# A change to a kernel

A Trainium2 kernel in raw Bass. Each change is traced through the code before it is run; then its result is given, and at the end why.

## The inputs

From the reference program:

~~~python
D_MODEL = 1024
BATCH = 1
SEQ = 512
DEPTH = 2
PLE_DIM = 256
EPS = 1e-6
BLOCK = 128
SB_HEADS = 8
SB_DIM = 64
SB_WIDTH = SB_HEADS * SB_DIM
HG_HEADS = 4
HG_DK = 128
HG_DV = 128
HG_QK = HG_HEADS * HG_DK
HG_V = HG_HEADS * HG_DV
HG_CHUNK = 64
AB_SPLITS = [SB_WIDTH] * 3 + [HG_QK] * 2 + [HG_V] * 2
AB_IN = sum(AB_SPLITS)
AB_OUT = SB_WIDTH + HG_V
SW_HEADS = 16
SW_KV_HEADS = 4
SW_DIM = 64
SW_GROUP = SW_HEADS // SW_KV_HEADS
WINDOW = 128
C_IN = (SW_HEADS + 2 * SW_KV_HEADS) * SW_DIM
C_OUT = SW_HEADS * SW_DIM
N_BUCKETS = 32
MAX_DISTANCE = 128
D_FF = 2816
CONV_W = 3
N_EVEN = (DEPTH + 1) // 2
N_ODD = DEPTH // 2
DEPTH_2 = 1
CHUNK = 64
Q_BLOCK = 128
DIFF_HEADS = 8
DIFF_DH = 64
DIFF_W = DIFF_HEADS * 2 * DIFF_DH
CH_HEADS = 8
CH_DH = 64
CH_W = CH_HEADS * CH_DH
CH_LEFT = 8
REL_CLIP = 128
PEER_HEADS = 8
PEER_NKEYS = 128
PEER_NEXP = PEER_NKEYS * PEER_NKEYS
PEER_DKEY = 128
PEER_TOPK = 16
PEER_BLOCK = 128
IN_COLS = sum(IN_SIZES)
_drawn_inputs = setup_inputs
def setup_inputs(seed=0):
    out = dict(first_inputs(seed))
    for name, value in second_inputs(seed + 1).items():
        if name != "x":
            out[name + "_2"] = value
    return out
def setup_inputs(seed=0):
    import zlib
    import numpy as np
    out = dict(_drawn_inputs(seed))
    spreads = {}
    factors = {'mix_norm': 3.307,
     'hg_out_norm': 5.742,
     'q_norm': 8.0,
     'k_norm': 8.0,
     'sinks': 8.0,
     'ffn_norm': 3.113,
     'ffn_conv_b': 3.078,
     'ple_norm': 8.0,
     'norm1_w_2': 6.333,
     'b_gate_2': 8.0,
     'diff_lq1_2': 8.0,
     'diff_lk1_2': 5.402,
     'diff_lq2_2': 4.599,
     'diff_lk2_2': 3.41,
     'diff_subln_w_2': 8.0,
     'chunk_rel_bias_2': 8.0,
     'norm2_w_2': 8.0,
     'peer_wq_2': 6.434,
     'peer_keys_2': 6.447,
     'peer_u_2': 7.09,
     'peer_v_2': 6.433,
     'final_norm_w_2': 2.782}
    for name, (base, spread) in spreads.items():
        noise = np.random.default_rng([zlib.crc32(name.encode()), seed]).standard_normal(out[name].shape)
        drawn = base * np.exp(spread * noise) if base else spread * noise
        out[name] = __import__('jax').numpy.asarray(drawn.astype(out[name].dtype))
    for name, factor in factors.items():
        out[name] = (out[name] * factor).astype(out[name].dtype)
    return out
~~~

## The kernel

This version passes the check below. Parts that the changes do not touch are left out, as marked.

~~~python
import math
from contextlib import ExitStack, contextmanager
import numpy as np
import concourse.bass as bass
import concourse.mybir as mybir
F32 = mybir.dt.float32
F32R = mybir.dt.float32r
U32 = mybir.dt.uint32
I32 = mybir.dt.int32
ACT = mybir.ActivationFunctionType
ALU = mybir.AluOpType
AX = mybir.AxisListType
P = 128
TOKENS = 512
BLOCKS = TOKENS // P
DENSE_BLOCKS = BLOCKS - 1
DENSE = DENSE_BLOCKS * P
# ... lines 18 to 30 left out
BUCKETS, WINDOW, MAX_DISTANCE = 32, 128, 128
# ... lines 32 to 38 left out
NEG = -1e30
CONST_WIDTHS = dict(ident=P, ones=P, neg_tri=P, neg_ones=P, neg_mask=P, strict=P, head_pair=P, iota=P,
                    distance=TOKENS, slopes=DIFF_HEADS, eps=1)
# ... lines 42 to 46 left out
def offsets(widths):
    at, out = 0, {}
    for name, width in widths.items():
# ... lines 50 to 54 left out
def t5_bucket(distance):
    exact = BUCKETS // 2
    large = exact + (np.log(np.maximum(distance, exact) / exact) / math.log(MAX_DISTANCE / exact)
                     * (BUCKETS - exact)).astype(np.int32)
    return np.where(distance < exact, np.maximum(distance, 0), np.minimum(large, BUCKETS - 1))
def constants():
    row, col = np.arange(P)[:, None], np.arange(P)[None, :]
    c = {}
    c["ident"] = row == col
# ... lines 64 to 70 stand in the diff
    y = np.arange(TOKENS)[None, :]
    c["distance"] = np.where((row < 64) & (y >= 448), 1e32, np.abs(row + 384 - y))
    levels = [((row // (2 * m)) == (col // (2 * m))) & (row % (2 * m) < m) & (col % (2 * m) >= m)
              for m in (64, 32, 16, 8, 4, 2, 1)]
    masks = np.concatenate(levels + [row == col], axis=1)
    c["slopes"] = np.broadcast_to(np.exp2(-8.0 * np.arange(1, 9) / DIFF_HEADS), (P, DIFF_HEADS))
    c["eps"] = np.full((P, 1), EPS)
    u = np.arange(2 * WINDOW + P - 1)[None, :]
    distance = 2 * WINDOW - 1 - u
    band = (distance >= 0) & (distance < WINDOW)
    buckets = np.where(row < BUCKETS, (t5_bucket(distance) == row) & band,
                       np.where((row == BUCKETS) & ~band, NEG, 0.0))
    resident = np.concatenate([np.broadcast_to(c[n], (P, w)).astype(np.float32)
                               for n, w in CONST_WIDTHS.items()], axis=1)
    return resident, masks.astype(np.float32), buckets.astype(np.float32)
# ... lines 86 to 88 left out
class Split:
    def __init__(self, memory, tiles, low=None):
        self.memory, self.tiles = memory, tiles
        self.low_memory = cut(memory, tiles * TOKENS, tiles * TOKENS) if low is None else low
# ... lines 93 to 96 left out
    def high(self, n):
        return cut(self.memory, n * TOKENS, TOKENS)
    def low(self, n):
        return cut(self.low_memory, n * TOKENS, TOKENS)
    def __call__(self, n):
        return self.high(n), self.low(n)
def cut(ap, start, size):
    return ap[:, bass.ds(start, size)]
# ... lines 105 to 114 left out
KB = 1024
X_AT = 14 * KB
B_AT = X_AT + 32 * KB
HN_AT = B_AT + 56 * KB
SMALL_AT = HN_AT + 32 * KB
def split_product(k, out, left, right, start, stop):
    for n, (a, b) in enumerate(((0, 0), (1, 0), (0, 1))):
        last = k.nc.tensor.matmul(out, left[a], right[b], start=start and n == 0, stop=stop and n == 2,
                                  skip_group_check=True)
# ... lines 124 to 126 left out
class Core:
    def __init__(self, nc, ctx, dram):
        self.nc, self.ctx, self.dram = nc, ctx, dram
        self.period = None
        self.h = self.sbuf("residual", [P, D_TILES * TOKENS])
# ... lines 132 to 138 left out
        self.banks = ctx.enter_context(nc.psum_tensor("banks", [P, 8, 512], F32))
        self.raw_in = [self.sem(f"weights_raw_in_{i}") for i in range(RING)]
        self.high_made = self.sem("weights_high_made")
        self.weights_ready = [self.sem(f"weights_split_{i}") for i in range(RING)]
        self.weights_used = [self.sem(f"weights_used_{i}") for i in range(RING)]
        self.meetings = self.sem("meetings")
        self.held = self.sem("held")
        self.filled = self.sem("dense_filled")
        self.freed = {"vector": self.sem("dense_freed_vector"), "scalar": self.sem("dense_freed_scalar")}
        self.x_high, self.x_low, self.squared, self.summed, self.inverted = (
            self.sem(s) for s in ("operand_high", "operand_low", "squared", "squares_summed", "norm_inverted"))
# ... lines 150 to 156 left out
    def scope(self, at=None):
        before = self.pointer
        if at is not None:
            self.pointer = at
        yield
        self.pointer = before
    def take(self, columns, dtype=F32):
        self.named += 1
        at = self.arena + self.pointer
        self.pointer += (4 * columns + 31) // 32 * 32
        return self.nc.alloc_sbuf_tensor_at(f"memory_{self.named}", [P, columns], dtype, offset=at)[:, :]
    def take_split(self, tiles):
        return Split(self.take(2 * tiles * TOKENS, F32R), tiles)
    def reserve(self, name, count):
        before = self.counts.get(name, 0)
        self.counts[name] = before + count
        return before
    def sem(self, name):
        if self.period is None:
            return self.ctx.enter_context(self.nc.semaphore(name))
        self.period_sems.append(self.period.enter_context(self.nc.semaphore(name)))
        return self.period_sems[-1]
# ... lines 179 to 182 left out
    def sem_from_one(self, name):
        self.from_one.append(self.sem(name))
        return self.from_one[-1]
    def plan(self, periods):
        stages, before = [], []
# ... lines 188 to 200 left out
    def opening(cleared, from_one):
        def tensor(pe):
            for sem in cleared:
                pe.sem_clear(sem)
            for sem in from_one:
                pe.sem_inc(sem, 1)
        return tensor
    def const(self, name):
        at, width = CONST_AT[name]
        return self.consts[:, at:at + width]
    def column(self, name, index=None):
        at, width = COLUMN_AT[name]
# ... lines 213 to 216 left out
        at = place * 2 * SLOT + n * P
# ... lines 218 to 241 left out
        self.memory = k.banks[:, index, :]
        self.before = k.users.get(index)
# ... lines 244 to 258 left out
        self.memory, self.before, self.free = k.banks[:, index, :], k.users.get(index), free
# ... lines 260 to 264 left out
    def __init__(self, k, memory, tiles, low=None):
# ... lines 266 to 279 left out
        begun, last = split_product(k, bank.memory, weight(k, pe, first + kk), operand(kk), kk == 0, kk == ktiles - 1)
# ... lines 281 to 283 left out
class Norm:
    def __init__(self, k, gain, memory, common, by_token=False):
        self.k, self.gain, self.memory, self.by_token = k, gain, memory, by_token
# ... lines 287 to 297 left out
    def scalar_tile(self, act, n):
        k = self.k
        h = cut(k.h, n * 512, 512)
        k.nc.scalar.activation(self.out.high(n), h, ACT.Copy, scale=k.column(self.gain, n)).then_inc(k.x_high, 1)
# ... lines 302 to 316 left out
    def tensor_sums(self, pe):
# ... lines 318 to 320 left out
        k.nc.tensor.matmul(self.sum_bank.memory, k.const("ones"), self.total, start=True,
                           stop=True).then_inc(k.filled, 1)
        if self.by_token:
            self.token_bank.await_free(pe)
            for b in range(BLOCKS):
                mm = k.nc.tensor.matmul(self.token_bank.memory[:, b:b + 1], self.total[:, b * P:(b + 1) * P],
                                        k.const("ones")[:, 0:1], start=True, stop=True, skip_group_check=True)
            mm.then_inc(k.filled, 1)
    def scalar_root(self, act):
        k = self.k
        self.sum_bank.await_filled(act)
        k.nc.scalar.activation(self.deviation, self.sum_bank.memory, ACT.Sqrt, bias=k.const("eps"),
                               scale=1.0 / D_MODEL).then_inc(k.freed["scalar"], 1)
        if self.by_token:
            self.token_bank.await_filled(act)
            k.nc.scalar.activation(self.token_deviation, self.token_bank.memory[:, 0:BLOCKS], ACT.Sqrt,
                                   bias=k.const("eps"), scale=1.0 / D_MODEL).then_inc(k.freed["scalar"], 1)
# ... lines 338 to 345 left out
class Common:
    def __init__(self, k):
# ... lines 348 to 350 left out
        with k.scope(at=SMALL_AT):
# ... lines 352 to 358 left out
def first_norm(k, normed, await_columns, await_input, await_consts):
    normed.begin()
    with k.scope(at=B_AT):
# ... lines 362 to 364 left out
    def scalar(act):
# ... lines 366 to 368 left out
        for n in range(D_TILES):
            await_input(act, n)
            a.activation(normed.out.high(n), tile(n), ACT.Copy, scale=k.column(normed.gain, n)).then_inc(k.x_high, 1)
# ... lines 372 to 388 left out
def normed_heads(k, normed, tiles, evacuate, parts, width, value_of, meet=False):
# ... lines 390 to 398 left out
    def tensor(pe):
# ... lines 400 to 404 left out
        for part in range(parts):
            for k0 in range(0, D_TILES, group):
# ... lines 407 to 410 left out
                for b in range(BLOCKS):
                    if k0 == 0:
                        value_banks[part][b].await_free(pe)
                    for kk in range(k0, k0 + group):
                        begun, mm = split_product(
# ... lines 416 to 419 left out
                    if k0 + group == D_TILES:
                        mm.then_inc(k.filled, 1)
# ... lines 422 to 426 left out
    def scalar(act):
        normed.scalar_root(act)
        for part in range(parts):
            for b in range(BLOCKS):
                value_banks[part][b].await_filled(act)
                k.nc.scalar.activation(value_of(part, b), value_banks[part][b].memory[:, 0:width], ACT.Copy,
# ... lines 433 to 457 left out
def feed_forward(k, layer, common, normed, after_norm):
    act_in = Operand(k, k.take(2 * FF_TILES * TOKENS, F32R), FF_TILES)
# ... lines 460 to 519 left out
    def scalar(act):
# ... lines 521 to 533 left out
        def high(s):
            act.wait_ge(multiplied, pairs_before + s + 1)
            a.activation(act_in.high(s), banks[s][1].memory, ACT.Copy).then_inc(k.x_high, 1)
# ... lines 537 to 545 left out
def layer_embedding(k, layer, common, normed, after_norm):
    source = common.embedding
    split = Operand(k, k.take(2 * PLE_TILES * TOKENS, F32R), PLE_TILES)
    scaled, gated, mixed = (k.lasting("ple_" + s) for s in ("scaled", "gated", "mixed"))
    before = layer * D_TILES
# ... lines 551 to 591 left out
    def scalar(act):
        a = k.nc.scalar
        act.wait_ge(common.embedding_in, 16 * (layer + 1))
        for n in range(PLE_TILES):
            a.activation(split.high(n), cut(source, n * 512, 512), ACT.Copy).then_inc(k.x_high, 1)
# ... lines 597 to 610 left out
class BiasRows:
    STORES = 2
    def __init__(self, k):
        self.k = k
        with k.scope(at=X_AT + 16 * KB):
            self.buckets, self.rows = k.take(BUCKET_ROWS), k.take(BUCKET_ROWS)
            self.table, self.chunk_rows = k.take(2 * REL_CLIP + 1), k.take(TOKENS + P - 1)
        self.loaded, self.built, self.written = (k.lasting("bias_" + s) for s in ("loaded", "built", "written"))
    def reserve(self):
        self.bank = Bank(self.k, "vector")
# ... lines 621 to 631 left out
    def vector(self, dve):
        k, v, chunk_rows, table = self.k, self.k.nc.vector, self.chunk_rows, self.table
        flat = TOKENS - 1 - REL_CLIP
# ... lines 635 to 637 left out
        v.tensor_scalar(chunk_rows[:, flat:], table[:, 0:TOKENS + P - 1 - flat], -1.0, None,
# ... lines 639 to 642 left out
    def store(self, act, n):
        k = self.k
        if n == 0:
            act.wait_ge(self.built, 2)
            rows, heads, width, to = self.chunk_rows, CH_HEADS, TOKENS + P - 1, k.dram["chunk_rows"]
# ... lines 648 to 657 left out
def opening_layer(k, common, hn, after_norm):
    LEVELS, PERIOD, STICK_AT, LAST = 7, 8, 9, 40
    BANDS = (0, 1, 3, 2)
    BAND_AT, BAND_SIZE = {0: 0, 1: 512, 3: 896, 2: 1024}, {j: TOKENS - P * j for j in range(BLOCKS)}
# ... lines 662 to 667 left out
        return [k.take(512, dtype) for _ in range(count)]
    with k.scope(at=X_AT):
        values_b, values_a = units(BLOCKS), units(BLOCKS)
        part, softplus, behind_0, behind_1, odd_queries = (k.take(n) for n in (1280, 1280, 256, 128, 512))
    with k.scope(at=B_AT):
        queries_a, keys_a, queries_b, keep, decay, forget = (units(4) for _ in range(6))
        k_turned, to_end, from_start, states = units(4)
    gathered, gated, squares, silu_gate = k_turned, to_end, from_start, decay
    difference, scores = forget[0:2], forget[2:4]
# ... lines 677 to 682 stand in the diff
    zero, one, inverse, share, lower, rest, chunk_decay, sums, factor = (columns(4) for _ in range(9))
    class Mixed(Operand):
        def high(self, n):
            return (stick_high if n % 2 else head_high)[n // 2]
        def low(self, n):
            return (stick_low if n % 2 else head_low)[n // 2]
    mixed = Mixed(k, stick_high[0], D_TILES, stick_low[0])
    (lower_made, sigmoids, adjusted, logged_f, scanned, silu_q, cleared,
     subtracted, exped, parts, crossed, merged, turned_k, k_copied, decayed, updated, states_made, attended, squared,
     sized, rooted, inverted_o, gathered_up, turned_out, gated_up, silu_g) = (k.sem("head_" + s) for s in (
# ... lines 693 to 695 left out
    (scored, absolute, exp_neg, log1p, summed, exponents, weighted, applied, half_high, half_low) = (
        k.sem("stick_" + s) for s in ("scored", "absolute", "exp_neg", "log1p", "softplus", "exponents", "weights",
                                      "applied", "half_high", "half_low"))
    behind_made, halves_cleared = k.sem("stick_behind"), k.sem("stick_halves_cleared")
    masks_in = k.sem("level_masks_in")
# ... lines 701 to 721 left out
    def stick_at(t):
        h, v = divmod(t - STICK_AT, 4)
# ... lines 724 to 752 left out
    def band_bank(j):
        at = BAND_AT[j]
        return cut(stick_banks[at // 512].memory, at % 512, BAND_SIZE[j])
# ... lines 756 to 764 left out
    def tensor(pe):
        mm = k.nc.tensor.matmul
# ... lines 767 to 813 left out
        def cross(kind, i, level):
            bank = await_cross_bank(use_of[kind, i, level])
            if kind == "level":
# ... lines 817 to 823 left out
                for c in range(BLOCKS):
                    t = slice(c * P, (c + 1) * P)
                    last = mm(bank[:, t], left[:, t], right[:, t], start=True, stop=True)
                last.then_inc(crossed, 1)
            elif kind == "turn":
                pe.wait_ge(decayed, 2 * i + 1)
                for c in range(BLOCKS - 1):
                    t = slice(c * P, (c + 1) * P)
                    last = k.nc.tensor.transpose(bank[:, t], to_end[:, t], k.const("ident"))
                last.then_inc(turned_k, 1)
            else:
# ... lines 835 to 837 left out
                for c in range(BLOCKS - 1):
                    t = slice(c * P, (c + 1) * P)
                    last = mm(bank[:, t], k_turned[:, t], cut(values_b[c], i * P, P), start=True, stop=True)
                last.then_inc(updated, 1)
        def attend(i):
# ... lines 843 to 849 left out
            for c in range(BLOCKS):
                t = slice(c * P, (c + 1) * P)
                last = mm(out_bank.memory[:, t], scores[i % 2][:, t], cut(values_b[c], i * P, P), start=True,
                          stop=c == 0, skip_group_check=True)
                if c:
                    last = mm(out_bank.memory[:, t], from_start[:, t], cut(states, (c - 1) * P, P), start=False,
                              stop=True, skip_group_check=True)
            last.then_inc(attended, 1)
        def turn_out(i):
            pe.wait_ge(gathered_up, i + 1)
            for c in range(BLOCKS):
                t = slice(c * P, (c + 1) * P)
                last = k.nc.tensor.transpose(out_bank.memory[:, t], gathered[:, t], k.const("ident"))
            last.then_inc(turned_out, 1)
        def stick_scores(h):
            pair = h // 2
# ... lines 866 to 871 stand in the diff
                dense[3 * pair - 1].await_read(pe)
            if h == 0:
                for bank in stick_banks:
                    bank.await_free(pe)
            elif h % 2:
                pe.wait_ge(half_low, pair + 1)
            else:
                pe.wait_ge(k.x_low, mixed.made_before + 2 * pair)
            pe.wait_ge(weighted, 3 * h)
# ... lines 881 to 887 stand in the diff
        def stick_triangles(h):
            pe.wait_ge(summed, 3 * h + 3)
            for j in BANDS:
                mm(band_bank(j), k.const("neg_tri"), band(softplus, j), start=False, stop=j == 3,
                   skip_group_check=True)
        def stick_ones(h):
            pe.wait_ge(behind_made, 3 * h + 3)
            for j in (0, 1, 2):
                last = mm(cut(band_bank(j), P, P), k.const("neg_ones"), cut(band(softplus, j + 1), 0, P), start=False,
                          stop=j == 2, skip_group_check=True)
                if j < 2:
                    last = mm(cut(band_bank(j), 2 * P, (2 - j) * P), k.const("neg_ones"), behind_1 if j else behind_0,
                              start=False, stop=True, skip_group_check=True)
                last.then_inc(exponents, 1)
        def stick_apply(h):
# ... lines 903 to 905 left out
            for j in range(BLOCKS):
                last = mm(stick_banks[0].memory[rows_of(h), j * P:TOKENS], cut(values_a[j], h * 64, 64), band(weights, j),
                          start=j == 0, stop=j == BLOCKS - 1, skip_group_check=True)
# ... lines 909 to 945 left out
    def vector(dve):
# ... lines 947 to 968 left out
        def scan(n):
            dve.wait_ge(logged_f, n + 1)
            for c in range(BLOCKS):
                t = slice(c * P, (c + 1) * P)
                v_.tensor_tensor_scan(decay[n][:, t], k.const("ones"), forget[n][:, t], 0.0, ALU.mult,
                                      ALU.add).then_inc(scanned, 1)
        def subtract(i, level):
# ... lines 976 to 987 left out
            meet = before[:, :, m - 1:m].broadcast_to([P, TOKENS // (2 * m), m])
# ... lines 989 to 1147 left out
    def scalar(act):
# ... lines 1149 to 1165 left out
        def copy_k(i):
# ... lines 1167 to 1169 left out
            a.activation(cut(k_turned, 0, 384), cut(cross_banks[use_of["turn", i, 0] % 2].memory, 0, 384),
                         ACT.Copy).then_inc(k_copied, 1)
# ... lines 1172 to 1174 left out
        def root(i):
            act.wait_ge(sized, i + 1)
            a.activation(factor, sums, ACT.Sqrt, bias=k.const("eps"), scale=1.0 / P).then_inc(rooted, 1)
# ... lines 1178 to 1180 left out
        def head_high_part(i):
            act.wait_ge(gated_up, i + 1)
            a.activation(mixed.high(2 * i), gated, ACT.Copy).then_inc(k.x_high, 1)
# ... lines 1184 to 1200 left out
        def stick_high_part(h):
            rows, n = rows_of(h), h // 2
            act.wait_ge(applied, h + 1)
            a.activation(stick_high[n][rows, :], stick_banks[0].memory[rows, :],
                         ACT.Copy).then_inc(k.x_high if h % 2 else half_high, 1)
        def evacuate_values(part, out):
            for b in range(BLOCKS):
                value_banks[part][b].await_filled(act)
                a.activation(out[b], value_banks[part][b].memory, ACT.Copy,
# ... lines 1210 to 1222 left out
            made[4 + n].await_read(act)
            a.activation(queries_b[n], queries_b[n], ACT.Silu).then_inc(silu_q, 1)
        for t in range(LAST + 1):
            active, (h, v) = heads_at(t), stick_at(t)
            for i, u in active:
                if 1 <= u <= LEVELS:
                    exponent(i, u - 1)
                if u == 8:
# ... lines 1231 to 1236 stand in the diff
                stick_softplus(h)
            if v == 1:
                stick_logs(h)
            if v == 2:
                stick_weights(h)
            if v == 3:
                stick_high_part(h)
            for i, u in active:
# ... lines 1245 to 1265 left out
        self.memory, self.at = k.take(count), 0
# ... lines 1267 to 1269 left out
def window_layer(k, common, normed, after_norm):
    STEPS, LAST, PAIRS, BAND = 32, 35, SW_HEADS // 2, 2 * P + 1
    with k.scope(at=X_AT):
# ... lines 1273 to 1276 left out
    with k.scope(at=0):
        probs = [k.take(2 * BAND) for _ in range(3)]
    with k.scope(at=B_AT):
# ... lines 1280 to 1282 left out
    with k.scope(at=B_AT):
# ... lines 1284 to 1286 left out
    with k.scope(at=SMALL_AT + 64):
# ... lines 1288 to 1335 left out
    def tensor(pe):
        mm = k.nc.tensor.matmul
        def square_sums(bank, of):
            return mm(bank, k.const("head_pair"), of, start=True, stop=True)
# ... lines 1340 to 1359 left out
        def score(t):
# ... lines 1361 to 1366 left out
            for f in range(2):
                if t == 0:
                    score_banks[f].await_free(pe)
                    mm(cut(score_banks[f].memory, 2 * P, 1), k.const("ident"), cut(k.const("strict"), 0, 1), start=True,
# ... lines 1371 to 1374 left out
                mm(cut(score_banks[f].memory, 2 * P - width(t), width(t)), normed_q[i % 2][rows, n * P:(n + 1) * P],
# ... lines 1376 to 1383 left out
        def turn_probs(t):
            bank = await_turn_bank(turn_uses["probs", t])
            pe.wait_ge(evened, 2 * t + 2)
            for f in range(2):
                for at in range(0, width(t), P):
                    last = k.nc.tensor.transpose(cut(bank, f * 256 + at, P), cut(buffer(t, f), at, P), k.const("ident"))
# ... lines 1390 to 1394 left out
        def apply(t):
# ... lines 1396 to 1405 left out
            for at in range(0, width(t), P):
                block = n + 1 - (width(t) - at) // P
                for f in range(2):
                    last = mm(bank[64 * f:64 * f + 64, n * P:(n + 1) * P],
                              cut(values, block * 256 + i // 2 * 64, 64), cut(turned[t % 3], f * 256 + at, P),
                              start=at == 0, stop=at + P == width(t), skip_group_check=True)
# ... lines 1412 to 1563 left out
    def scalar(act):
# ... lines 1565 to 1571 left out
        def opening_root(n):
            sums[n].await_filled(act)
            a.activation(first_deviation[n], sums[n].memory, ACT.Sqrt, bias=k.const("eps"),
                         scale=1.0 / 64 if n < 2 else 1.0).then_inc(k.freed["scalar"], 1)
        def opening_value(b):
            value_banks[b].await_filled(act)
            a.activation(cut(values, b * 256, 256), value_banks[b].memory[:, 0:256], ACT.Copy,
                         scale=normed.token_rstd[:, b:b + 1]).then_inc(k.freed["scalar"], 1)
        def copy_keys(j):
            for half in range(2):
# ... lines 1582 to 1584 left out
                a.activation(cut(key_pairs[to, :], at, 512), cut(key_pairs[of, :], at, 512), ACT.Copy).then_inc(keys_copied, 1)
# ... lines 1586 to 1589 left out
        def copy(t):
# ... lines 1591 to 1594 left out
            a.activation(halves(turned[t % 3], t), halves(turn_banks[use % 2].memory, t), ACT.Copy).then_inc(copied, 1)
# ... lines 1596 to 1598 left out
        def root(i):
# ... lines 1600 to 1602 left out
            a.activation(deviation, turn_banks[use % 2].memory, ACT.Sqrt, bias=k.const("eps")).then_inc(rooted, 1)
        def high(i):
            act.wait_ge(attended, 4 * i + 4)
            a.activation(mixed.high(i), out_banks[i % 2].memory, ACT.Copy).then_inc(k.x_high, 1)
# ... lines 1607 to 1643 left out
def branches(k, common, normed, after_norm):
    DIFF_STEPS, STEPS, LAST = 32, 48, 53
    with k.scope(at=X_AT):
# ... lines 1647 to 1654 left out
    with k.scope(at=X_AT):
# ... lines 1656 to 1660 left out
    with k.scope(at=gate_at):
        merged_high = k.take(8 * 512, F32R)
    with k.scope(at=low_at):
        merged = Operand(k, merged_high, 8, k.take(8 * 512, F32R))
    with k.scope(at=SMALL_AT + 64):
# ... lines 1666 to 1714 left out
    last = [(Bank(k, "vector"), Bank(k, None, (gated_c, n + 1)), Bank(k, None, (k.x_low, merged.made_before + n + 1)))
            for n in range(D_TILES)]
# ... lines 1717 to 1728 left out
        at = t // 4 % 2 * 8 + (f * 4 + t % 4 if t < DIFF_STEPS else t % 4 * 2 + f)
# ... lines 1730 to 1734 left out
    def tensor(pe):
        mm = k.nc.tensor.matmul
        def score(t):
            for f in range(2):
# ... lines 1739 to 1748 left out
                mm(score_banks[f].memory[:, 0:(n + 1) * P], queries[rows, tile * 512 + n * P:tile * 512 + (n + 1) * P],
# ... lines 1750 to 1756 left out
        def turn_probs(t, f):
# ... lines 1758 to 1762 left out
            for b in range(t % 4 + 1):
                last_turn = k.nc.tensor.transpose(bank[:, b * P:(b + 1) * P], buffer(t, f)[:, b * P:(b + 1) * P],
                                                  k.const("ident"))
            last_turn.then_inc(turned_up, 1)
        def apply(t, f):
# ... lines 1768 to 1778 left out
            for b in range(n + 1):
# ... lines 1780 to 1783 left out
                applied = mm(out, turned[number % 3][:, b * P:(b + 1) * P], value, start=b == 0, stop=b == n,
                             skip_group_check=True)
            applied.then_inc(attended, 1)
        def turn_out(group):
            bank = await_turn_bank(turn_uses[group])
            pe.wait_ge(gathered_up, group + 1)
            for b in range(BLOCKS):
                last_turn = k.nc.tensor.transpose(bank[:, b * P:(b + 1) * P],
                                                  gathered[group % 2][:, b * P:(b + 1) * P], k.const("ident"))
# ... lines 1793 to 1841 left out
    def vector(dve):
# ... lines 1843 to 1861 left out
        def mask(pair):
            dve.wait_ge(table_in[pair % 2], 16 * (pair // 2 + 1))
            both = cut(table, pair % 2 * 1024, 1024).rearrange("p (h n) -> p h n", h=2)
            v.memset(both[0:64, :, 448:512], -NEG).then_inc(masked, 1)
# ... lines 1866 to 1973 left out
    def scalar(act):
        a = k.nc.scalar
        def make_bias(head):
            if head >= 2:
                act.wait_ge(biased, 8 * (head - 1))
            a.activation(bias[head % 2], k.const("distance"), ACT.Copy,
                         scale=cut(k.const("slopes"), head, 1)).then_inc(bias_made, 1)
        def load_table(pair):
# ... lines 1982 to 1985 left out
            act.dma_start(cut(table, pair % 2 * 1024, 1024).rearrange("p (h n) -> p h n", h=2),
                          skewed(k.dram["chunk_rows"][2 * pair:2 * pair + 2], 2, TOKENS + P - 1, TOKENS)
# ... lines 1988 to 1992 left out
        def copy(t, f):
# ... lines 1994 to 1998 left out
            a.activation(turned[number % 3][:, 0:w], turn_banks[use % 2].memory[:, 0:w], ACT.Copy).then_inc(copied, 1)
# ... lines 2000 to 2006 left out
        def high(group):
            operand, n = (out_d, group) if group < 8 else (out_c, group - 8)
            act.wait_ge(turned_up, turn_uses[group] + 1)
            a.activation(operand.high(n), turn_banks[turn_uses[group] % 2].memory, ACT.Copy,
                         scale=k.column("subln", 0) if group < 8 else 1.0).then_inc(k.x_high, 1)
        def merged_high_tile(n):
            act.wait_ge(merge_made, n + 1)
            a.activation(merged.high(n), last[n][2].memory, ACT.Copy).then_inc(k.x_high, 1)
# ... lines 2015 to 2056 left out
def expert_layer(k, common, normed):
    SLOTS, UNITS = PEER_KEYS // 2, 2 * PEER_KEYS
    BATCH, DEPTH, PORTION, GROUP, GROUPS_KEPT = 4, 4, 32, 4, 3
    batches, per_portion, portions = DENSE // BATCH, PORTION // BATCH, DENSE // PORTION
# ... lines 2061 to 2078 left out
    with k.scope(at=HN_AT):
        hn = Operand(k, k.take(2 * D_TILES * TOKENS, F32R), D_TILES)
    key_table = common.embedding
    with k.scope(at=X_AT):
        scores = [k.take(lists * P), k.take(lists * P)]
        sums = [k.take(PEER_HEADS * TOPK * TOPK) for _ in range(2)]
    with k.scope(at=B_AT):
        queries = k.take(D_TILES * TOKENS)
        turned = k.take(3 * DENSE)
        buffers = [k.take(2 * DENSE) for _ in range(2)]
# ... lines 2089 to 2094 left out
    with k.scope(at=X_AT):
        staging = [k.take(PEER_KEYS * PORTION) for _ in range(2)]
    with k.scope(at=scratch_at):
# ... lines 2098 to 2102 left out
    with k.scope(at=X_AT):
        gates, kept = [k.take(GROUP * DENSE) for _ in range(2)], [k.take(GROUP * DENSE) for _ in range(2)]
        assert k.pointer <= B_AT
    with k.scope(at=scratch_at):
        gates.insert(1, k.take(GROUP * DENSE))
        kept.insert(1, k.take(GROUP * DENSE))
        assert k.pointer <= scratch_at + 16 * KB
    with k.scope(at=B_AT):
        operand = k.take(2 * 4 * DENSE, F32R)
    with k.scope(at=B_AT):
        of_block = [k.take(D_MODEL) for _ in range(BLOCKS)]
    with k.scope(at=HN_AT):
        parts = [k.take(D_MODEL) for _ in range(2 * BLOCKS)]
    with k.scope(at=HN_AT):
        gain_row, results = k.take(D_MODEL), [k.take(D_MODEL) for _ in range(2)]
    with k.scope(at=HN_AT + 16 * KB):
# ... lines 2119 to 2130 left out
    gated = [cut(x, 0, DENSE) for x in common.work[2:4]]
# ... lines 2132 to 2135 left out
    def hn_tile(side, n):
        half = cut(hn.memory, side * D_TILES * TOKENS, D_TILES * TOKENS)
# ... lines 2138 to 2140 left out
    def operand_high(n):
        return cut(operand, n * DENSE, DENSE)
    def operand_low(n):
        return cut(operand, (4 + n) * DENSE, DENSE)
# ... lines 2145 to 2152 left out
    uses, before = [], []
    for i, home in enumerate(homes):
        uses.append(homes[:i + 1].count(home))
        before.append(max([j for j in range(i) if homes[j] == home], default=None))
# ... lines 2157 to 2181 left out
    shares = cut(scratch_bank.memory, 0, DENSE)
# ... lines 2183 to 2185 left out
    tokens = k.banks[:, 6:8, :].rearrange("p b n -> p (b n)")
# ... lines 2187 to 2195 left out
        place, half = unit_place(unit)[0], unit % 2 * D_MODEL
# ... lines 2197 to 2245 left out
        at = slot - first_slot - SLOTS
# ... lines 2247 to 2257 left out
    def tensor(pe):
        mm = k.nc.tensor.matmul
        def score(r, s):
# ... lines 2261 to 2269 left out
            b = ORDER[r]
            half = slice(64 * s, 64 * s + 64)
            for h in range(PEER_HEADS):
                last = mm(score_banks[h // 4].memory[:, h % 4 * P:(h % 4 + 1) * P],
                          queries[half, (b * PEER_HEADS + h) * P:(b * PEER_HEADS + h + 1) * P],
                          key_table[half, h * P:(h + 1) * P], start=True, stop=True, skip_group_check=True)
            last.then_inc(scored, 1)
        def turn_residual():
# ... lines 2278 to 2285 stand in the diff
            for n in range(D_TILES):
                for side in range(2):
                    last = mm(tokens[:, n * P:(n + 1) * P], hn_tile(side, n)[:, DENSE_BLOCKS].bitcast(F32),
                              k.const("ident"), start=side == 0, stop=side == 1, skip_group_check=True)
            last.then_inc(tokens_turned, 1)
        def hidden(n):
            bank = hidden_banks[n]
            bank.await_free(pe)
            unit_begins(pe, n)
            for kk in range(D_TILES):
                if n == 0:
                    hn.await_tile(pe, kk)
                begun, last = split_product(k, by_block(cut(bank.memory, 0, DENSE)),
# ... lines 2299 to 2303 left out
        def turn_choices(r):
# ... lines 2305 to 2308 left out
            for n in range(3):
                last = k.nc.tensor.transpose(score_banks[0].memory[:, n * P:(n + 1) * P], chosen[:, n * P:(n + 1) * P],
                                             k.const("ident"))
            last.then_inc(turned_up, 1)
        def matrix(g):
# ... lines 2314 to 2322 left out
            for t in range(BATCH):
                last = mm(by_key[:, t, :], cut(hots[g % DEPTH], t * P, P), cut(hots[g % DEPTH], (BATCH + t) * P, P),
                          start=True, stop=True, skip_group_check=True)
# ... lines 2326 to 2339 left out
                    score(r, n - SCORE_AT[r])
                if n == TURN_AT[r]:
                    turn_choices(r)
            hidden(n)
            for g in matrix_after.get(n, ()):
                matrix(g)
        for b in range(DENSE_BLOCKS):
            for half in range(2):
                bank = out_banks[2 * b + half]
                bank.await_free(pe)
                for n in range(4):
                    mm(bank.memory[:, n * P:(n + 1) * P],
                       cut(k.h, (4 * half + n) * TOKENS + b * P, P), k.const("ident"), start=n == 0, stop=False,
                       skip_group_check=True)
        def apply(e, b, half):
            place = unit_place(PEER_KEYS + e)[0]
            values = [k.ring[:, (2 * place + side) * SLOT + e % 2 * D_MODEL:
                             (2 * place + side) * SLOT + (e % 2 + 1) * D_MODEL] for side in range(2)]
            return split_product(
                k, out_banks[2 * b + half].memory, [x[:, b * P:(b + 1) * P] for x in (operand_high(e % 4), operand_low(e % 4))],
                [w[:, half * 512:(half + 1) * 512] for w in values], False, e == PEER_KEYS - 1)
        for e in range(PEER_KEYS - 2):
            unit_begins(pe, PEER_KEYS + e)
            pe.wait_ge(ready, e + 1)
            for b in range(DENSE_BLOCKS):
# ... lines 2365 to 2379 left out
    def sparse(dve, i):
        v = k.nc.vector
        j = i % DOTS
        row = gathered[homes[i]]
# ... lines 2384 to 2386 left out
        if i < DOTS:
            v.tensor_tensor_reduce(out=row, in0=row, in1=tokens, scale=1.0, scalar=0.0, op0=ALU.mult, op1=ALU.add,
                                   accum_out=cut(hid, j, 1)).then_inc(eaten, 1)
        else:
# ... lines 2391 to 2395 left out
            v.scalar_tensor_tensor(out=tokens, in0=row, scalar=cut(applied, j, 1), in1=tokens if j else residual,
                                   op0=ALU.mult, op1=ALU.add).then_inc(eaten, 1)
    def vector(dve):
# ... lines 2399 to 2413 left out
        def route(r):
# ... lines 2415 to 2425 left out
            def ranked(count, width, values, spare, top, where):
# ... lines 2427 to 2431 left out
                for n in range(count):
                    v.max_index(of(where, n, TOPK)[:, 0:8].bitcast(U32), of(top, n, TOPK)[:, 0:8], of(values, n, width))
# ... lines 2434 to 2438 left out
                for n in range(count):
                    last = v.max_index(of(where, n, TOPK)[:, 8:16].bitcast(U32), of(top, n, TOPK)[:, 8:16],
# ... lines 2441 to 2446 left out
            v.tensor_copy(ranks_row, k.const("iota")[:, 0:TOPK])
# ... lines 2448 to 2483 left out
        def one_hot(g):
# ... lines 2485 to 2487 left out
            v.tensor_tensor(hots[g % DEPTH].rearrange("p (s t n) -> p s t n", s=2, t=BATCH),
                            iota.unsqueeze(1).unsqueeze(1).broadcast_to(both),
                            turned[:, 0:2 * DENSE].rearrange("p (s t) -> p s t", s=2)[
# ... lines 2491 to 2497 left out
        def gate(e):
# ... lines 2499 to 2504 left out
            if group == 0:
                n = PEER_KEYS - GROUP + e
                dve.wait_ge(activated, n + 1)
                hidden_part = cut(buffers[n // 2 % 2], n % 2 * DENSE, DENSE)
            else:
                hidden_part = cut(kept[place], e % GROUP * DENSE, DENSE)
# ... lines 2511 to 2570 left out
    def scalar(act):
        a = k.nc.scalar
        def unit_split(unit):
# ... lines 2574 to 2580 left out
            a.activation(high, raw, ACT.Copy).then_inc(unit_high, 1)
        def copy_scores(r, s):
# ... lines 2583 to 2585 left out
            for n in range(2):
                a.activation(scores[0][:, (2 * s + n) * 512:(2 * s + n + 1) * 512], score_banks[n].memory,
                             ACT.Copy).then_inc(copied, 1)
        def keep_residual():
            act.wait_ge(residual_turned, 1)
            act.wait_ge(k.x_low, hn.made_before + D_TILES)
            for n in range(2):
                a.activation(residual[:, n * 512:(n + 1) * 512], token_banks[n].memory, ACT.Copy).then_inc(residual_kept, 1)
        def activate(n):
# ... lines 2595 to 2598 left out
            a.activation(buffer[:, n % 2 * DENSE:(n % 2 + 1) * DENSE], cut(bank.memory, 0, DENSE),
# ... lines 2600 to 2603 left out
        def empty_choices(r):
            b = ORDER[r]
            act.wait_ge(turned_up, r)
            for n in range(3):
                a.activation(cut(turned, n * DENSE + b * P, P), score_banks[0].memory[:, n * P:(n + 1) * P],
                             ACT.Copy).then_inc(emptied, 1)
        def copy_matrix(g):
# ... lines 2611 to 2616 left out
            a.activation(by_key[:, :, at:at + BATCH],
                         score_banks[g % 2].memory.rearrange("p (n t) -> p n t", t=BATCH),
                         ACT.Copy).then_inc(matrix_copied, 1)
# ... lines 2620 to 2623 left out
        def scale_rows(g):
            act.wait_ge(hot, g + 1)
            for t in range(BATCH):
                row = cut(hots[g % DEPTH], t * P, P)
                a.activation(row, row, ACT.Copy, scale=cut(turned, 2 * DENSE + g * BATCH + t, 1)).then_inc(scaled, 1)
        act.dma_start(key_table, k.dram["peer_keys"]).then_inc(keys_in, 16)
        normed.scalar_root(act)
        for n in range(D_TILES):
            act.wait_ge(normalised, n + 1)
            a.activation(hn_tile(0, n), by_block(common.work[n % 2]), ACT.Copy).then_inc(k.x_high, 1)
# ... lines 2634 to 2641 left out
        for n in range(PEER_KEYS):
            for r in range(1, BLOCKS):
                if n in (SCORE_AT[r], SCORE_AT[r] + 1):
                    copy_scores(r, n - SCORE_AT[r])
                if n == TURN_AT[r]:
                    empty_choices(r)
                    if r == BLOCKS - 1:
                        a.activation(iota, k.const("iota"), ACT.Copy).then_inc(iota_placed, 1)
                        act.wait_ge(emptied, 3 * DENSE_BLOCKS)
                        a.activation(shares, cut(turned, 2 * DENSE, DENSE), ACT.Copy).then_inc(iota_placed, 1)
# ... lines 2652 to 2665 left out
        for e in range(PEER_KEYS):
# ... lines 2667 to 2677 left out
            a.activation(operand_high(e % 4), gated[e % 2], ACT.Copy).then_inc(high_made, 1)
            if e >= 3:
                unit_split(PEER_KEYS + e)
        a.activation(spare[:, 0:1], k.const("eps"), ACT.Sqrt)
        for n, b in enumerate(ORDER):
# ... lines 2683 to 2690 left out
            a.activation(deviation[:, BLOCKS + n:BLOCKS + n + 1], deviation[:, n:n + 1], ACT.Sqrt, bias=k.const("eps"),
# ... lines 2692 to 2767 left out
def program(nc, dram):
    ctx = ExitStack()
    with ctx:
        k = Core(nc, ctx, dram)
        with k.scope(at=0):
            common = Common(k)
        with k.scope(at=X_AT):
            x = k.take(2 * D_TILES * TOKENS, F32R)
        with k.scope(at=HN_AT):
            hn = k.take(2 * D_TILES * TOKENS, F32R)
# ... lines 2778 to 2782 left out
        def layer(i):
            with k.scope(at=B_AT):
                stages = [load_embedding(k, i, common)] + feed_forward(k, i, common, ffn_norm[i], ple_norm[i])
            with k.scope(at=B_AT):
# ... lines 2787 to 2859 left out
def weight_stream(a):
# ... lines 2861 to 2869 left out
    def alternating(gate, mix):
        both = [feature(w, t).reshape(D_TILES, t, P, P) for w, t in ((gate, D_TILES), (mix, PLE_TILES))]
        return np.concatenate(both, axis=1).reshape(-1, P, P)
# ... lines 2873 to 2891 left out
    qd, kd, vd, qc, kc, vc, gd, gc = np.split(w2, np.cumsum([1024] * 3 + [512] * 3 + [1024] * 2)[:-1], axis=1)
    def woven(*parts):
        return np.concatenate([feature(w, t).reshape(-1, t, P, P) for w, t in parts], axis=1).reshape(-1, P, P)
# ... lines 2895 to 2901 left out
    v = np.roll(v, 4, axis=0)
    tiles += [u.reshape(-1, P, P), v.reshape(-1, P, P)]
    stream = np.concatenate(tiles)
    return np.ascontiguousarray(stream.reshape(-1, SLOT_TILES, P, P).transpose(0, 2, 1, 3)).reshape(-1, P, SLOT)
def column_array(a):
    def down(v):
        return v.reshape(-1, P).T
    def rows(v):
        return np.broadcast_to(v.reshape(1, -1), (P, v.size))
# ... lines 2911 to 2916 left out
    c["q_norm"], c["k_norm"] = (np.concatenate([a[n][0]] * 2)[:, None] for n in ("q_norm", "k_norm"))
    c["b_gate"], c["sinks"] = down(a["b_gate_2"][0]), rows(a["sinks"][0])
    c["lambdas"] = rows(np.concatenate([a[n][0] for n in ("diff_lq1_2", "diff_lk1_2", "diff_lq2_2", "diff_lk2_2")]))
    c["rel_bias"] = np.repeat(np.concatenate([a["rel_bias"], np.ones((P - BUCKETS, SW_HEADS), np.float32)]),
                              P // SW_HEADS, axis=1)
    out = np.concatenate([c[n] for n in COLUMN_WIDTHS], axis=1)
    assert out.shape == (P, COLUMN_N)
    return np.ascontiguousarray(out)
def feature_major(x, tiles):
    return np.ascontiguousarray(x.reshape(TOKENS, tiles, P).transpose(2, 1, 0)).reshape(P, tiles * TOKENS)
def host_arrays(a):
    keys = a["peer_keys_2"][0].transpose(1, 3, 0, 2).reshape(P, PEER_HEADS * PEER_KEYS)
    table = np.ascontiguousarray(a["chunk_rel_bias_2"][0][:, ::-1])
    resident, masks, buckets = constants()
    return {"x": feature_major(a["x"][0], D_TILES), "consts": resident, "masks": masks, "buckets": buckets, "columns": column_array(a),
            "weights": weight_stream(a), "final_row": np.ascontiguousarray(np.broadcast_to(a["final_norm_w_2"], (P, D_MODEL))),
            "peer_keys": np.ascontiguousarray(keys),
            "peer_u": np.ascontiguousarray(a["peer_u_2"][0]), "peer_v": np.ascontiguousarray(a["peer_v_2"][0]),
            "p": np.stack([feature_major(a["p"][i, 0], PLE_TILES).reshape(P, PLE_TILES, TOKENS) for i in range(2)]),
            "chunk_table": table}
def build(nc, shapes):
    dram = {n: nc.dram_tensor(f"in_{n}", s, F32, kind="ExternalInput").ap() for n, s in shapes.items()}
# ... lines 2939 to 2953 left out
~~~

## The check

Each version is built for the chip and then run in the instruction-level simulator with its race detector on. The run must end, and the outputs must be finite and agree with the reference within bounds. A version can fail by a data race, a semaphore race, a deadlock, NaN or inf, wrong values, a read of memory that it has not written, or a refusal by the build. The simulator fills memory that was never written with NaN and refuses most reads of bytes that still belong to an earlier tile. The race detector takes semaphore waits and drains, with what follows from them, as order. Queue order serves between TensorE's matmuls and transposes, except in the row-tile case below; on another engine it does not order a compute instruction's write after an earlier compute instruction's read, whatever the distance. It also counts as data races, when nothing orders them, two engines on one PSUM bank and 32-partition quadrant, reads included; two matmuls from different row tiles of one tiling mode into one bank and quadrant; and two Pool instructions in which different Q7 cores both read or both write the same 16 partitions, the cores being counted from each operand's start partition. A wait on an engine's compute instruction covers its earlier compute instructions. Most reads of SBUF or PSUM bytes last written under another tensor's name are refused, padding included.

## Change 1, to the kernel above

~~~diff
--- before.py
+++ after.py
@@ -64,7 +64,7 @@
     c["ones"] = np.ones((P, P))
     c["neg_tri"] = np.where(row >= col, -1.0, 0.0)
     c["neg_ones"] = -np.ones((P, P))
-    c["neg_mask"] = np.where(row >= col, NEG, 0.0)
+    c["neg_mask"] = np.where(row >= col, -2.0 ** 100, 0.0)
     c["strict"] = row < col
     c["head_pair"] = (row // 64) == (col // 64)
     c["iota"] = np.broadcast_to(col, (P, P))
@@ -677,6 +677,9 @@
     q_part, k_part = common.work[0:2], common.work[2:4]
     with k.scope(at=B_AT):
         stick_high, head_low, head_high, stick_low = (units(4, F32R) for _ in range(4))
+    with k.scope(at=X_AT + 29 * KB + 512):
+        exact = {name: k.take(P, F32R) for name in ('ident', 'neg_mask')}
+    exact_made = k.sem("exact_constants")
     masks, weights = common.embedding, part
     with k.scope(at=SMALL_AT + 64):
         columns = Columns(k, 40)
@@ -866,6 +869,7 @@
             queries = odd_queries if h % 2 else queries_a[pair]
             if h == 0:
                 pe.wait_ge(halves_cleared, 1 + SB_HEADS // 2)
+                pe.wait_ge(exact_made, len(exact))
             if pair == 0:
                 made[9].await_read(pe)
             else:
@@ -881,7 +885,7 @@
             for j in BANDS:
                 mm(band_bank(j), keys_a[pair][:, j * P:(j + 1) * P], queries[:, j * P:TOKENS],
                    start=j != 3, stop=False, skip_group_check=True)
-                last = mm(cut(band_bank(j), 0, P), k.const("ident"), k.const("neg_mask"), start=False, stop=True,
+                last = mm(cut(band_bank(j), 0, P), exact["ident"], exact["neg_mask"], start=False, stop=True,
                           skip_group_check=True)
                 if j != 1:
                     last.then_inc(scored, 1)
@@ -1231,6 +1235,9 @@
                     end_exponents(i)
                 if u == 9:
                     copy_k(i)
+            if t == STICK_AT - 2:
+                for name, tile in exact.items():
+                    a.activation(tile, k.const(name), ACT.Copy).then_inc(exact_made, 1)
             if t == STICK_AT:
                 rows.await_written(act)
             if v == 0:
@@ -2278,8 +2285,8 @@
             for bank in token_banks:
                 bank.await_free(pe)
             for n in range(D_TILES):
-                last = mm(tokens[:, n * P:(n + 1) * P], cut(k.h, n * TOKENS + DENSE, P), k.const("ident"), start=True,
-                          stop=True, skip_group_check=True)
+                last = k.nc.tensor.transpose(tokens[:, n * P:(n + 1) * P], cut(k.h, n * TOKENS + DENSE, P),
+                                             k.const("ident"))
             last.then_inc(residual_turned, 1)
         def turn_tokens():
             pe.wait_ge(residual_kept, 2)
~~~

### Trace

1. The hunks in order.
 - `constants()`: the `neg_mask` value goes from NEG (-1e30) to `-2.0 ** 100`.
 - `opening_layer` memory: two F32R tiles of 128 columns at `X_AT + 29 * KB + 512`, and a semaphore `exact_made`.
 - `stick_scores`: for h == 0, a wait for `exact_made` >= 2 on TensorE.
 - `stick_scores`: the mask matmul reads the two new tiles in place of the F32 constants; its output is the first 128 columns of each band in the stick banks.
 - opening `scalar`: two ACT copies at t == 7, each incrementing `exact_made`.
 - `expert_layer`, `turn_residual`: eight identity matmuls become `transpose` into `tokens` (banks 6 and 7).

2. Is the new constant still a mask, and does it survive F32R? -2^100 is about -1.27e30, finite, with a mantissa of one bit. The identity holds only 0 and 1. Rounding to a reduced mantissa changes neither, and every product is 0 or -2^100, so each output element is one exact term. -1e30 would not have had that property. A masked score differs by 27% at a size where exp gives zero either way, and the softplus of so negative a score is zero. No sum of a few such terms nears fp32's limit of 3.4e38. Values hold.

3. Do the two tiles overlap living tiles in the X region? In the layer's own X_AT scope:
 - `values_b, values_a`: 8 units of 512 columns, 8 * 2048 = 16384 bytes.
 - `part`, `softplus`: 1280 columns each, 5120 + 5120 = 10240.
 - `behind_0`: 1024. `behind_1`: 512. `odd_queries`: 2048.
 
 The sum is 30208 bytes, and 29 * 1024 + 512 = 30208. The new scope starts on the first free byte. Two tiles of 512 bytes end at 31232, and `B_AT = X_AT + 32 * KB` is at 32768. No overlap with these nor with the B_AT units, and 1536 bytes remain.

4. Who else uses X_AT + 30208 to 31232? `BiasRows` starts at X_AT + 16 KB with two takes of BUCKET_ROWS, a table of 257 columns and `chunk_rows` of 639. BUCKET_ROWS is not printed; the `buckets` array built in `constants()` has 2 * 128 + 127 = 383 columns. With that width the tiles take 1536 + 1536 + 1056 + 2560 = 6688 bytes, ending at 23072. That lies below 30208.
 `x` in `program` takes 2 * 8 * 512 * 4 = 32768 bytes at X_AT, so it does cover the new tiles. The layer's operand is passed as `hn`, at HN_AT, and the first norm's scratch is at B_AT. The role of `x` as target of the following norm fits `after_norm`; the exact call is left out. That norm comes after the output product, and a vector wait on the product's fill covers TensorE's earlier reads, since a wait on an engine's compute instruction covers its earlier compute instructions. Nothing printed reads `x` before then. Lines 662 to 667 are left out and cannot be checked.

5. Are the bytes written under their own name before the read? The writer is `a.activation(tile, k.const(name), ACT.Copy).then_inc(exact_made, 1)`, once for `ident` and once for `neg_mask`. The reader stands behind `pe.wait_ge(exact_made, len(exact))`, and len is 2. Both increments come from one engine, and both are needed, so the wait is met only after both copies complete. It stands in the h == 0 branch; heads 1 to 7 follow it in TensorE's program order. The wait closes this: write before read, same tensor name.

6. Can that wait deadlock? `stick_at(t)` does `divmod(t - STICK_AT, 4)`, so at t = 9, h = 0, v = 0, where ScalarE calls `stick_softplus(0)`. ScalarE makes the tiles at t = 7, after the active head's `exponent(0, 6)` if head 0 begins at t = 0. That exponent may need TensorE's level product of t = 7. TensorE would have to issue `stick_scores(0)` before its own work of t = 7 to close a cycle. The line that calls it is left out; the first consumer is at t = 9, and one step of lead would put the call at t = 8, still later than 7. The copies themselves have no wait of their own and sit before `rows.await_written(act)` at t = 9, so that wait cannot hold them back. No cycle appears in the printed lines.

7. Is the source constant present when ScalarE reads it? `scalar_root` on the same engine already reads `k.const("eps")`, a column of the same resident array, before the loop. How many DMAs load the array is not printed, but `constants()` concatenates all the `CONST_WIDTHS` entries into one input. Nothing suggests separate arrivals.

8. Does `exact_made` need clearing or collide? It is made by `k.sem` among the layer's other semaphores, with a name of its own, is incremented by ScalarE only, reaches 2 and has one waiter. `opening(cleared, ...)` handles the period's semaphores. No other increment can meet the wait.

9. Is the new matmul legal? Stationary and moving are both F32R, like `split_product`'s operands, with 128 partitions and 128 columns, and the tiles come from an instruction writing F32R. Output is F32 in `banks`. The flags stay: start=False after a score matmul with `start=j != 3`. For j = 1, band 1 begins at 512 (bank 1, columns 0 to 383) and its start clears that bank; j = 3 at 896 (columns 384 to 511) then overwrites on clear bits, and its mask accumulates. As the Trainium skill's PSUM page says, a matmul without the first flag adds where the bit is set. The score matmul sets these columns first. Operand dtype plays no part in that rule.

10. Do the two loop names hurt? `name` and `tile` become locals of the opening `scalar`. No printed line of that function uses either name otherwise; lines 1149 to 1222 are partly left out.

11. Does the transpose yield the same data? Before: `k.h` slice as stationary, identity as moving, giving slice.T. Now `transpose(out, in, ident)` gives the same 128 by 128 result. Input and output are both F32, so no dtype mismatch arises; the PSUM page's two-slot trap concerns 1- and 2-byte elements only. n = 0 to 3 fill bank 6, n = 4 to 7 bank 7, each slice inside one bank. Clearing bits on each loses nothing, as nothing accumulates here, and the data of the earlier slices stay.

12. Is the order around it kept? `bank.await_free(pe)` still precedes, and `last.then_inc(residual_turned, 1)` rides on the eighth transpose, whose completion covers the earlier seven. `keep_residual` waits for 1. Next, `turn_tokens` waits for `residual_kept` >= 2 and starts each slice with `start=side == 0`, so it overwrites whatever bits the transposes left.

13. Weighing. No fault was followed to a failure. Riskiest is the new pair of tiles in the X region: the byte sum ends exactly at their start, and `pe.wait_ge(exact_made, len(exact))` closes their first read. What remains open is the left-out scopes and the exact step at which TensorE calls `stick_scores(0)`. The forecast is that the version passes.

Verdict before the run: it passes the check (chance of passing: 85 in 100).

### Result

The version passed the check. It also gave the right result on a Trainium2 chip.

## Why change 1 passed

A near version failed with a data race:

~~~text
RaceCondition: Single-core race (core 0)
WRITE(memory_63_111) without proper synchronization with prior op READ(memory_83_131) which is PE instruction #485, but this WRITE is only synchronized with PE instructions through #476.
Prior Instruction I-2999 :  PE Matmult out=[dt.float32@banks_set+2560:[[4096, 128], [1, 128]]] in=[dt.float32r@memory_84_132_set:[[128, 128], [1, 128]], dt.float32r@memory_83_131_set:[[128, 128], [1, 128]]] start_tensor_calc=False stop_tensor_calc=True tile_size=(128, 128) tile_position=(0, 0)  update:S[stick_scored]++1
[cut]
~~~

From that version to this one:

~~~diff
--- before.py
+++ after.py
@@ -678,5 +678,5 @@
     with k.scope(at=B_AT):
         stick_high, head_low, head_high, stick_low = (units(4, F32R) for _ in range(4))
-    with k.scope(at=B_AT + 48 * KB):
+    with k.scope(at=X_AT + 29 * KB + 512):
         exact = {name: k.take(P, F32R) for name in ('ident', 'neg_mask')}
     exact_made = k.sem("exact_constants")
@@ -2356,6 +2356,7 @@
                 bank.await_free(pe)
                 for n in range(4):
-                    k.nc.tensor.transpose(bank.memory[:, n * P:(n + 1) * P],
-                                          cut(k.h, (4 * half + n) * TOKENS + b * P, P), k.const("ident"))
+                    mm(bank.memory[:, n * P:(n + 1) * P],
+                       cut(k.h, (4 * half + n) * TOKENS + b * P, P), k.const("ident"), start=n == 0, stop=False,
+                       skip_group_check=True)
         def apply(e, b, half):
             place = unit_place(PEER_KEYS + e)[0]
~~~

The weak place is where `exact` lies. Both tiles are read by the mask matmul for every head up to `SB_HEADS`, so nothing else may write those bytes meanwhile.

The near version put them at `B_AT + 48 * KB`. Six groups of `units(4)` fill 6 × 4 × 2048 = 49152 bytes = 48 KB, so `k_turned` starts exactly there.

Counting back confirms it: `exact` is memory_83 and memory_84, the sixteen F32R units are 67 to 82, and `k_turned, to_end, from_start, states` are 63 to 66. The message names a write of memory_63 against a read of memory_83, the identity tile, by a matmul that updates `stick_scored`. The writer is likely `copy_k` or a write through `gathered = k_turned`; the message does not name it. It was ordered only through PE #476, the read is #485. The diff's other hunk changes matmuls of the expert layer and touches neither tile.

Here `X_AT + 29 * KB + 512` is the first byte after 30208 bytes of X units, and 1024 bytes end at 31232, below `B_AT`. `pe.wait_ge(exact_made, len(exact))` orders the first read. The rule, unordered write after read, comes from the message; the addresses come from the code.

The trace in hindsight. Step 3 decided it: 16384 + 10240 + 1024 + 512 + 2048 = 30208 recounts, and step 5 closes the first read. Step 4 rests on an unseen BUCKET_ROWS and on a guess about `x`. `Split` starts the low half of `x` at 16384 bytes, so the new tiles lie under its low tiles 6 and 7; `scalar_tile` writes only the high half, and the line that writes the low half, with its wait, is left out. Step 6 guesses TensorE's step lead, step 7 the load of the constants, and step 10 rests on partly left-out lines. The pass settles the deadlock, constants and overlap doubts for the simulator; the chip run, a right result, is a separate witness.

To carry over. When a tile is added at a hand-set offset, sum the units already placed in that region in bytes, and check that no unit on the same bytes is written while the new tile is still read.
